# A change to a kernel

A Trainium2 kernel in raw Bass. Each change is traced through the code before it is run; then its result is given, and at the end why.

## The inputs

From the reference program:

~~~python
D_MODEL = 1024
BATCH = 1
SEQ = 1024
DEPTH = 2
CTX_LEN = 256
GRID_W = 64
CHUNK = 128
Q_BLOCK = 128
W_A = D_MODEL // 4
A_HEADS = 4
A_HEAD_DIM = W_A // A_HEADS
W_B = D_MODEL // 4
POOL_WINDOWS = (2, 4, 8, 16)
B_GROUP = W_B // len(POOL_WINDOWS)
V_DIM = 64
W_C = D_MODEL // 2
MLA_HEADS = W_C // V_DIM
QK_NOPE = 64
QK_ROPE = 32
QK_HEAD = QK_NOPE + QK_ROPE
Q_RANK = 256
KV_RANK = 128
D_MIX = W_A + W_B + W_C
SPLIT_POINTS = (2 * W_A, 2 * W_A + W_B, 2 * W_A + W_B + Q_RANK, 2 * W_A + W_B + Q_RANK + KV_RANK)
D_IN = 2 * W_A + W_B + Q_RANK + KV_RANK + QK_ROPE
D_FF = -(-8 * D_MODEL // (3 * 256)) * 256
ROPE_BASE = 10000.0
EPS = 1e-6
N_MOD = 6
kernel_name = "hybrid_parallel_groups_dit_block"
_drawn_inputs = setup_inputs
def setup_inputs(seed: int = 0) -> dict:
    key = jax.random.key(seed)
    ks = jax.random.split(key, 28)
    f32 = jnp.float32
    def nrm(k, shape, scale):
        return jax.random.normal(k, shape, f32) * scale
    def gain(k, shape):
        return 1.0 + 0.02 * jax.random.normal(k, shape, f32)
    L = DEPTH
    return {
        "x": nrm(ks[0], (BATCH, SEQ, D_MODEL), 1.0),
        "c": nrm(ks[1], (BATCH, D_MODEL), 1.0),
        "ctx": nrm(ks[2], (BATCH, CTX_LEN, D_MODEL), 1.0),
        "c_ctx": nrm(ks[3], (D_MODEL,), 1.0),
        "norm1_g": gain(ks[4], (L, D_MODEL)),
        "norm2_g": gain(ks[5], (L, D_MODEL)),
        "w_ada": nrm(ks[6], (L, D_MODEL, N_MOD * D_MODEL), 0.5 * D_MODEL ** -0.5),
        "b_ada": nrm(ks[7], (L, N_MOD * D_MODEL), 0.02),
        "w_in": nrm(ks[8], (L, D_MODEL, D_IN), D_MODEL ** -0.5),
        "sgu_norm_g": gain(ks[9], (L, W_A)),
        "w_spatial": nrm(ks[10], (L, A_HEADS, CHUNK, CHUNK), CHUNK ** -0.5),
        "b_spatial": gain(ks[11], (L, A_HEADS, CHUNK)),
        "w_pool": nrm(ks[12], (L, len(POOL_WINDOWS), B_GROUP, B_GROUP), B_GROUP ** -0.5),
        "pool_scale": gain(ks[13], (L, W_B)),
        "q_a_norm_g": gain(ks[14], (L, Q_RANK)),
        "w_q_b": nrm(ks[15], (L, Q_RANK, MLA_HEADS * QK_HEAD), Q_RANK ** -0.5),
        "kv_a_norm_g": gain(ks[16], (L, KV_RANK)),
        "w_kv_b": nrm(ks[17], (L, KV_RANK, MLA_HEADS * (QK_NOPE + V_DIM)), KV_RANK ** -0.5),
        "q_norm_g": gain(ks[18], (L, QK_HEAD)),
        "k_norm_g": gain(ks[19], (L, QK_HEAD)),
        "w_out": nrm(ks[20], (L, D_MIX, D_MODEL), D_MIX ** -0.5),
        "w_gate_up": nrm(ks[21], (L, D_MODEL, 2 * D_FF), D_MODEL ** -0.5),
        "w_down": nrm(ks[22], (L, D_FF, D_MODEL), D_FF ** -0.5),
    }
def setup_inputs(seed=0):
    import zlib
    import numpy as np
    out = dict(_drawn_inputs(seed))
    spreads = {}
    factors = {'ctx': 8.0,
     'c_ctx': 3.38,
     'norm1_g': 8.0,
     'norm2_g': 27.691,
     'sgu_norm_g': 66.336,
     'b_spatial': 69.834,
     'pool_scale': 54.044,
     'q_a_norm_g': 43.526,
     'kv_a_norm_g': 50.246,
     'q_norm_g': 43.25,
     'k_norm_g': 41.374}
    for name, (base, spread) in spreads.items():
        noise = np.random.default_rng([zlib.crc32(name.encode()), seed]).standard_normal(out[name].shape)
        drawn = base * np.exp(spread * noise) if base else spread * noise
        out[name] = __import__('jax').numpy.asarray(drawn.astype(out[name].dtype))
    for name, factor in factors.items():
        out[name] = (out[name] * factor).astype(out[name].dtype)
    return out
~~~

## The kernel

This version passes the check below. Parts that the changes do not touch are left out, as marked.

~~~python
import math
from contextlib import ExitStack
import concourse.bass as bass
from concourse import mybir
F32 = mybir.dt.float32
F32R = mybir.dt.float32r
ALU = mybir.AluOpType
ACT = mybir.ActivationFunctionType
AX = mybir.AxisListType
P = 128
DM = 1024
KT = DM // P
CTX = 256
SEQ = 1024
NTOK = CTX + SEQ
DEPTH = 2
HEADS = 8
# ... lines 18 to 23 left out
WINDOWS = (2, 4, 8, 16)
HALO = max(WINDOWS) // 2
EPS = 1e-6
SCALE = QKD ** -0.5
BLOCKS = ((0, CTX), (CTX, 512), (CTX + 512, 512))
NMAX = 512
# ... lines 30 to 46 left out
N_ST = 4
ADA_W = 512
ADA_K = 4
ADA_M = 6 * DM // ADA_W
N_ADA = 4
ADA_N = ADA_M * KT // ADA_K
def full(l, b):
    return not (l == DEPTH - 1 and b == 0)
def layer_blocks(l):
    return [b for b in range(len(BLOCKS)) if full(l, b)]
class Count:
    def __init__(self, nc, ctx, known):
        self.nc, self.ctx, self.known = nc, ctx, known
        self.sems, self.total, self.value = {}, {}, {}
    def sem(self, name):
        if name not in self.sems:
            self.sems[name] = self.ctx.enter_context(self.nc.semaphore(name))
            self.total[name] = 0
        return self.sems[name]
    def inc(self, name, key=None, by=1):
        s = self.sem(name)
        self.total[name] += by
        self.value[name, key] = name, self.total[name]
        return s, by
    def alias(self, name, key, of):
        self.value[name, key] = of, self.total[of]
# ... lines 73 to 78 left out
    def at(self, name, key=None, plus=0):
        of, value = self.known.get((name, key), (name, 1))
        return self.sem(of), value + plus
def build(nc, t_in, known):
    ctx = ExitStack()
    with ctx:
        C = Count(nc, ctx, known)
        inc, at = C.inc, C.at
# ... lines 87 to 97 left out
        ones = sb("ones", [P, P])
        half = sb("half", [P, 1])
        t32 = sb("t32", [P, 2, NMAX])
        silu_c = sb("silu_c", [P, 2, KT, 2])
        diag = sb("diag", [P, NMAX])
        flag = sb("flag", [P, 8])
        nst = sb("nst", [P, 8])
        trig = sb("trig", [P, SEQ // P, 2, ROPE // 2])
        var, ssum = t32[:, 0, :], t32[:, 1, :]
        psum = ctx.enter_context(nc.psum_tensor("psum", [P, 8, 512], F32))
        qk_scr = nc.dram_tensor("qk_scr", [DEPTH, 2, HEADS, QKD, 2, NTOK], F32).ap()
        v_scr = nc.dram_tensor("v_scr", [DEPTH, HEADS, NTOK, 2 * VD], F32).ap()
        y_scr = nc.dram_tensor("y_scr", [DEPTH, DM, NTOK], F32).ap()
        b_scr = nc.dram_tensor("b_scr", [DEPTH, 2, P, NTOK], F32).ap()
# ... lines 112 to 123 stand in the diff
            ("yraw_place", [P, KT, NMAX], F32), ("ada_raw", [P, N_ADA, ADA_K, ADA_W], F32), ("ada_row", [2, 2, ADA_W], F32)])
        (nrm_t, wqkv_hi, wqkv_lo, pq_hi, pq_lo, u_sb, v_sb, vtok, kr_sb, qk, qk_sq, v_st, st_qk, mixo, yst,
         stat, krt) = overlay([
             ("nrm_t", [P, 4, NMAX], F32), ("wqkv_hi", [P, 2 * NQ + NKV], F32R), ("wqkv_lo", [P, 2 * NQ + NKV], F32R),
             ("pq_hi", [P, 3, NMAX], F32R), ("pq_lo", [P, 3, NMAX], F32R),
             ("u_sb", [P, 2, NMAX], F32), ("v_sb", [P, 2, NMAX], F32),
             ("vtok", [P, 4, 256], F32), ("kr_sb", [P, NMAX], F32),
             ("qk", [P, 2, 2, HEADS, QKD], F32), ("qk_sq", [P, 2, HEADS, QKD], F32),
             ("v_st", [P, 2, HEADS, 2, VD], F32R), ("st_qk", [QKD, N_ST, 2, 256], F32R),
             ("mixo", [P, 2, 256], F32), ("yst", [P, 2, NMAX], F32),
# ... lines 134 to 142 stand in the diff
        sg, gu32 = fnrm_t[:, 0:2, :], fnrm_t[:, 2:4, :]
        def pcol(name, a=0, b=None):
            s, e = PRM[name]
            return prm[:, s + a:(s + b if b is not None else e)]
        block = ctx.enter_context(nc.Block())
        start, stream = {}, []
        for l in range(DEPTH):
            for b in range(len(BLOCKS)):
                start["p1", l, b] = len(stream)
                stream += [(l, c) for c in P1_CHUNKS[full(l, b)]]
# ... lines 153 to 162 left out
        def t_groups(nk):
            return [(k, min(4, nk - k)) for k in range(0, nk, 4)]
# ... lines 165 to 192 left out
        def tok_products(l, b, s, t):
            return ([("q", 0), ("q", 1)] if full(l, b) else []) + [("kv", 0), ("kv", 1)]
# ... lines 195 to 198 left out
                    for _t in range(dict(sub_tiles(BLOCKS[_x[1]][1]))[_x[2]]):
                        tok_seq += [(_l, _x[1], _x[2] + _t) + p for p in tok_products(_l, _x[1], _x[2], _t)]
        def tok_bank(l, b, t, kind, c):
            return 4 + tok_seq.index((l, b, t, kind, c)) % 3
        def norm_next(l, b):
            i = layer_blocks(l).index(b)
# ... lines 205 to 212 stand in the diff
                pe.wait_ge(*at("kr_sb", (pl, pb)))
            else:
                pe.wait_ge(*at("dn_acc_end", (pl, pb)))
        def subs():
            return [(l, x[1], x[2]) for l in range(DEPTH) for x in p1_schedule(l) if x[0] == "tok"]
        def prev_sub_wait(eng, l, b, s, w):
            i = subs().index((l, b, s))
# ... lines 220 to 222 left out
            if w == 1 or full(pl, pb):
                eng.wait_ge(*at("qk_tr", (pl, pb, pss, w, HEADS - 1)))
            if w == 1:
                eng.wait_ge(*at("v_store", (pl, pb, pss)))
        def head_seq():
            return [(l, b, s, w, h) for l, b, s in subs() for w in ((0, 1) if full(l, b) else (1,)) for h in range(HEADS)]
        def prev_head_wait(eng, l, b, s, w, hd):
            i = head_seq().index((l, b, s, w, hd))
            if i >= N_ST:
                eng.wait_ge(*at(f"qk_store{hd % N_ST}", head_seq()[i - N_ST]))
        def att_plan(l):
            st, tg = [], []
            for hd in range(HEADS):
                for i, (col, nk) in enumerate(steps(l)):
                    st.append((hd, i, col, nk))
            out = []
            for g, (hd, i, col, nk) in enumerate(st):
                grp = []
                for k0, n in t_groups(nk):
                    grp.append((len(tg), k0, n))
                    tg.append((g, k0, n))
                out.append(grp)
            return st, out
        psum_flat = psum[:, :, :].rearrange("p a n -> p (a n)")
        def scores(g, nk):
            at0 = (g % 2) * NTOK
            return psum_flat[:, at0:at0 + nk * P]
        def score_parts(g, nk):
            cuts = (0, 512, 1024, NTOK) if g % 2 == 0 else (0, 256, 768, NTOK)
            parts = [(a, min(b, nk * P) - a) for a, b in zip(cuts, cuts[1:]) if a < nk * P]
            return parts if g % 2 == 0 else parts[1:] + parts[:1]
        def t_of(l, g):
            return g - 3 if 0 <= g - 3 < len(att_plan(l)[0]) else None
# ... lines 256 to 261 stand in the diff
            st, groups = att_plan(l)
            G = len(st)
            npair = len(steps(l)) // 2
            for g in range(att_iterations(l)):
                q = t_of(l, g)
                def t_hi(tg, k0, n):
                    act.wait_ge(*at("t_mm", (l, tg)))
                    if k0 == 0 and q // 2 >= 2:
                        act.wait_ge(*at("pv_mm", (l,) + divmod(q // 2 - 2, npair)))
                    if k0 == 0 and q // 2 < 2:
                        act.wait_ge(*at("att_free", l))
                    act.activation(pt_hi[:, (q // 2) % 2, k0:k0 + n, (q % 2) * P:(q % 2) * P + P],
                                   psum[:, 5 + tg % 2, 0:n * P].rearrange("p (k n) -> p k n", n=P), ACT.Copy)\
                       .then_inc(*inc("t_hi", (l, tg)))
                ts = groups[q] if q is not None else []
                if ts:
                    t_hi(*ts[0])
                e = g - 1
                if 0 <= e < G:
                    hd, i, col, nk = st[e]
                    act.wait_ge(*at("amax", (l, e)))
                    if e >= 4:
                        act.wait_ge(*at("t_mm", (l, groups[e - 4][-1][0])))
                    act.activation(prob[:, e % 4, 0:nk * P], scores(e, nk), ACT.Exp, bias=amax[:, 1, e % 4:e % 4 + 1], scale=SCALE,
# ... lines 286 to 291 stand in the diff
                    if pr >= 2:
                        act.wait_ge(*at("yc", (l,) + divmod(pr - 2, npair)))
                    act.activation(yc_lo[:, pr % 2, :], psum[VD:2 * VD, 7, 0:256], ACT.Copy)\
                       .then_inc(*inc("yc_lo", (l,) + divmod(pr, npair)))
        @block.sync
        def _(sp):
            sp.dma_start(silu_c[:, 0], t_in["c"]).then_inc(*inc("c_in", by=16))
            sp.dma_start(ident[:, :], t_in["ident"]).then_inc(*inc("consts", by=16))
            sp.dma_start(trig[:, :, :, :], t_in["trig"]).then_inc(*inc("consts", by=16))
            sp.dma_start(ada_p[:, :, :], t_in["ada_p"]).then_inc(*inc("consts", by=16))
            sp.dma_start(prm[:, :], t_in["prm"][0]).then_inc(*inc("prm", 0, 16))
            def load_ada(j):
                if j >= N_ADA:
                    sp.wait_ge(*at("ada_mm", j - N_ADA))
                sp.dma_start(ada_raw[:, j % N_ADA], t_in["w_ada"][j // ADA_N, j % ADA_N]).then_inc(*inc(f"ada_in{j % N_ADA}", j, 16))
            for j in range(ADA_N):
                load_ada(j)
                if j == ADA_N // 2:
                    sp.dma_start(X[:, :, :], t_in["x"].rearrange("(k p) n -> p k n", p=P)).then_inc(*inc("x_in", by=16))
            def load_chunks(n0, count):
                for n in range(n0, min(n0 + count, n_chunks)):
# ... lines 313 to 315 left out
                    sp.dma_start(raw[:, n % 2, :], t_in["w"][l, c]).then_inc(*inc(f"w_in{n % 2}", n, 16))
            def load_chunks_loop(n0, turns):
                l, c0 = stream[n0]
                with sp.Fori(0, turns, 1) as i:
                    for j in range(4):
                        src = t_in["w"][l, bass.ds(i * 4 + (c0 + j), 1)].rearrange("o p n -> (o p) n")
                        sp.wait_ge(C.sem("w_lo"), i * 4 + (n0 + j - 1))
                        sp.dma_start(raw[:, (n0 + j) % 2, :], src).then_inc(C.sem(f"w_in{(n0 + j) % 2}"), 16)
                for j in range(2):
                    C.skip(f"w_in{j}", 32 * turns)
# ... lines 326 to 332 stand in the diff
                    sp.wait_ge(*at("ada_mm", ADA_N - 1))
                sp.dma_start(qk[:, :, :, :, :].rearrange("p a b c d -> p (a b c d)")[:, 0:2 * NQ + NKV], t_in["wqkv"][l])\
                  .then_inc(*inc("wqkv_in", l, 16))
                for what, *arg in p1_schedule(l):
                    if what in ("norm", "wqkv", "tok"):
                        continue
                    b = arg[0]
                    c0, T = BLOCKS[b]
                    cs = P1_CHUNKS[full(l, b)]
                    if what == "in":
                        lo, hi = arg[1], min(arg[2], len(cs))
                        load_chunks(start["p1", l, b] + 2 + lo, hi - lo)
                        if hi == N_IN:
                            for i in range(2):
                                sp.wait_ge(*at("b_out", (l, b, i)))
                                sp.dma_start(b_scr[l, i, :, c0:c0 + T], yst[:, i, :T]).then_inc(*inc("b_store", (l, b, i), 16))
                    elif what == "mix":
                        for s, nt in sub_tiles(T):
                            sp.wait_ge(*at("mix_out", (l, b, s, 1)))
                            cs0 = c0 + s * P
                            sp.dma_start(y_scr[l, 0:256, cs0:cs0 + nt * P].rearrange("(i p) n -> p i n", p=P),
                                         mixo[:, :, :nt * P]).then_inc(*inc("ya_store", (l, b, s), 16))
                    elif what == "head":
                        s, nt = arg[1], dict(sub_tiles(T))[arg[1]]
                        cs0 = c0 + s * P
                        sp.wait_ge(*at("v_lo", (l, b, s)))
                        for t in range(nt):
                            sp.dma_start(v_scr[l, :, cs0 + t * P:cs0 + t * P + P, :].rearrange("h p d -> p h d"),
                                         v_st[:, t].rearrange("p h two d -> p h (two d)").bitcast(F32))\
                              .then_inc(*inc("v_store", (l, b, s), 16))
                        for w in ((0, 1) if full(l, b) else (1,)):
                            for hd in range(HEADS):
# ... lines 365 to 388 stand in the diff
                def head_loads(hd, j):
                    one = bass.ds(hd, 1)
                    sp.dma_start(kh[:, j].bitcast(F32), qk_scr[l, 1, one].rearrange("o d s n -> (o d) s n")).then_inc(C.sem(f"kqv{j}"), 16)
                    sp.dma_start(qh[:, j, :, q0:].bitcast(F32), qk_scr[l, 0, one, :, :, q0:].rearrange("o d s n -> (o d) s n")).then_inc(C.sem(f"kqv{j}"), 16)
                    sp.dma_start(vh[:, j].bitcast(F32), v_scr[l, one].rearrange("o (t p) d -> p (o t) d", p=P)).then_inc(C.sem(f"kqv{j}"), 16)
                    C.skip(f"kqv{j}", 48)
                def yc_store(hd, j, pr):
                    col = steps(l)[2 * pr][0]
                    sp.dma_start(y_scr[l, 2 * 256 + hd * VD:2 * 256 + hd * VD + VD, col:col + 256] if isinstance(hd, int) else
                                 y_scr[l].rearrange("(h d) n -> h d n", d=VD)[bass.ds(hd + HEADS, 1), :, col:col + 256]
# ... lines 399 to 410 stand in the diff
                        sp.wait_ge(*at("pv_mm", (l, hd, npair - 1)))
                        head_loads(hd + 2, hd % 2)
                for b in layer_blocks(l):
                    c0, T = BLOCKS[b]
                    n0 = start["out", l, b]
# ... lines 416 to 421 stand in the diff
                      .then_inc(*inc("y_in", (l, b), 16))
                    for m in range(KT):
                        load_chunks(n0 + 2 + m, 1)
                        if l == 0:
                            load_ada(ADA_N + layer_blocks(l).index(b) * KT + m)
                for b in layer_blocks(l):
# ... lines 428 to 431 left out
                    if l == DEPTH - 1:
                        c0, T = BLOCKS[b]
                        sp.wait_ge(*at("dn_acc_end", (l, b)))
                        sp.dma_start(t_in["out"][:, c0 - CTX:c0 - CTX + T].rearrange("(k p) n -> p k n", p=P),
                                     X[:, :, c0:c0 + T]).then_inc(*inc("out", by=16))
# ... lines 437 to 445 left out
        def split_hi(act, n):
# ... lines 447 to 452 left out
            act.activation(w_hi[:, slot, :], raw[:, slot, :], ACT.Copy).then_inc(*inc("w_hi", n))
# ... lines 454 to 460 left out
        def split_hi_loop(act, n0, i, per, j, last):
# ... lines 462 to 464 left out
            act.activation(w_hi[:, n % 2, :], raw[:, n % 2, :], ACT.Copy).then_inc(C.sem("w_hi"), 1)
# ... lines 466 to 472 left out
        def _(act):
            def norm_piece(l, which, b, piece, under=None):
                c0, T = BLOCKS[b]
# ... lines 476 to 517 left out
            def in_chunk(l, b, i):
                c0, T = BLOCKS[b]
# ... lines 520 to 522 left out
                src = psum[:, i % 2, :T]
# ... lines 524 to 544 left out
                elif c == 9:
                    act.activation(kr_sb[:, :T], src, ACT.Copy).then_inc(*inc("in_free", (kb, i)))
# ... lines 547 to 554 left out
            def tok(l, b, s):
# ... lines 556 to 558 left out
                for t in range(nt):
                    for kind, c in tok_products(l, b, s, t):
# ... lines 561 to 565 left out
                        if kind == "q":
                            act.activation(qk[:, 0, t, 4 * c:4 * c + 4].rearrange("p h d -> p (h d)"), psum[:, bank, 0:384],
                                           ACT.Copy, scale=stat[:, 16 + s + t:17 + s + t]).then_inc(*inc("tok_act", key))
                        else:
                            src = psum[:, bank, :].rearrange("p (h d) -> p h d", d=P)
# ... lines 571 to 576 left out
                act.activation(krt[:, :nt, :], psum[:, 3, 0:nt * P].rearrange("p (t d) -> p t d", d=P)[:, :, P - ROPE:P],
                               ACT.Copy).then_inc(*inc("krt", (l, b, s)))
# ... lines 579 to 605 left out
            for l in range(DEPTH):
# ... lines 607 to 610 left out
                for what, *arg in p1_schedule(l):
                    if what == "norm":
                        norm(l, 0, arg[0])
                    elif what == "wqkv":
                        act.wait_ge(*at("wqkv_in", l))
                        act.activation(wqkv_hi[:, :], qk_flat, ACT.Copy).then_inc(*inc("wqkv_hi", l))
                    elif what == "in":
                        for i in range(arg[1], min(arg[2], len(P1_CHUNKS[full(l, arg[0])]))):
# ... lines 619 to 633 stand in the diff
                    n0 = start["out", l, b]
                    act.wait_ge(*at("y_in", (l, b)))
                    act.wait_ge(C.sem("w_used"), n0)
                    for k in range(KT):
                        act.activation(h_hi[:, k, :T], yraw[:, k, :T], ACT.Copy).then_inc(*inc("y_hi", (l, b, k)))
                    for m in range(KT):
                        split_hi(act, n0 + m + 2)
                        if l == 0:
                            j = layer_blocks(l).index(b) * KT + m
# ... lines 643 to 646 left out
                for b in layer_blocks(l):
                    c0, T = BLOCKS[b]
# ... lines 649 to 655 left out
                    with act.Fori(0, FT // 2, 1) as i:
                        for j in range(2):
# ... lines 658 to 663 left out
                            act.activation(gu_hi[:, bass.ds(i * 2 + j, 1), :T].rearrange("p o n -> p (o n)"),
                                           gu32[:, j, :T], ACT.Copy).then_inc(C.sem("gu_hi"), 1)
                    C.skip("sg", FT); C.skip("gu_hi", FT); C.skip("w_hi", 2 * FT)
                    n1 = n0 + 2 * FT
                    nxt = norm_next(l, b)
# ... lines 669 to 675 left out
        def _(dve):
            dve.memset(ones[:, :], 1.0).then_inc(*inc("ones"))
            dve.memset(half[:, :], -0.5).then_inc(*inc("ones"))
            dve.memset(flag[:, 0:1], 0.0).then_inc(C.sem("gu_lo"), 2)
            C.skip("gu_lo", 2)
            dve.memset(flag[:, 1:2], 0.0).then_inc(C.sem("gu32"), 2)
            C.skip("gu32", 2)
            dve.memset(flag[:, 2:3], 0.0).then_inc(C.sem("sg"), 2)
            def ada_end(l):
# ... lines 685 to 690 left out
                for which in range(2):
                    ng = ada_p[:, l, 8 * which:8 * which + 8]
                    dve.scalar_tensor_tensor(gain[:, l, which], mod[:, l, 24 * which + 8:24 * which + 16, :], 1.0,
                                             ng.unsqueeze(2).to_broadcast([P, KT, 2]), ALU.add, ALU.mult).then_inc(*inc("mod", l))
# ... lines 695 to 698 left out
            def norm_piece(l, which, b, piece):
                c0, T = BLOCKS[b]
# ... lines 701 to 729 left out
            def in_chunk(l, b, i):
                c0, T = BLOCKS[b]
# ... lines 732 to 746 left out
            def mix(l, b):
# ... lines 748 to 757 left out
                for s, nt in sub_tiles(T):
                    if s or (l, b) > (0, 0):
                        prev = (l, b, s - 2) if s else at_prev(l, b) + (sub_tiles(BLOCKS[at_prev(l, b)[1]][1])[-1][0],)
# ... lines 761 to 772 left out
            def tok(l, b, s):
                nt = dict(sub_tiles(BLOCKS[b][1]))[s]
                for t in range(nt):
                    for c in range(2):
                        key = (l, b, s + t, "kv", c)
                        dve.wait_ge(*at("tok_act", key))
                        src = psum[:, tok_bank(*key), :].rearrange("p (h d) -> p h d", d=P)
# ... lines 780 to 810 left out
            for l in range(DEPTH):
# ... lines 812 to 825 left out
                st, groups = att_plan(l)
                G, npair = len(st), len(steps(l)) // 2
                for g in range(att_iterations(l)):
                    e, q = g - 1, t_of(l, g)
                    if 0 <= e < G:
                        hd, i, col, nk = st[e]
# ... lines 832 to 840 left out
                    pr, pv_part = pv_of(l, g - 1)
# ... lines 842 to 847 left out
                    def t_lo(tg, k0, n):
# ... lines 849 to 852 left out
                    ts = groups[q] if q is not None else []
# ... lines 854 to 862 left out
                for b in layer_blocks(l):
                    c0, T = BLOCKS[b]
# ... lines 865 to 878 left out
                for b in layer_blocks(l):
                    c0, T = BLOCKS[b]
# ... lines 881 to 903 left out
                    nxt = norm_next(l, b)
                    pieces = {1: "sum0", 3: "sum1", 5: "var", 7: "diag"} | {9 + k: str(k) for k in range(KT + 1)}
                    for j in range(3 * KT):
                        split_lo(dve, n1 + j + 2)
                        m = j // 3
                        if j % 3 == 2:
                            dve.wait_ge(C.sem("w_used"), n1 + 3 * m + 3)
                            dve.scalar_tensor_tensor(X[:, m, c0:c0 + T], psum[:, m % 4, :T], mod[:, l, 40 + m, s:s + 1],
                                                     X[:, m, c0:c0 + T], ALU.mult, ALU.add).then_inc(*inc("dn_acc", (l, b, m)))
# ... lines 913 to 916 left out
        def _(pool):
            def norm(l, which, b):
                nt, key = BLOCKS[b][1] // P, (l, which, b)
                pool.wait_ge(*at("norm_var", key))
                pool.tensor_tensor(nst[:, 4:4 + nt], nst[:, 0:nt], half[:, 0:1].to_broadcast([P, nt]), ALU.pow).then_inc(*inc("norm_r", key))
            def small_pow(dst, src, n, name, key):
                pool.tensor_tensor(stat[:, dst:dst + n], stat[:, src:src + n], half[:, 0:1].to_broadcast([P, n]), ALU.pow).then_inc(*inc(name, key))
# ... lines 924 to 940 left out
            def head(l, b, s):
# ... lines 942 to 951 left out
                for w in ws:
# ... lines 953 to 956 left out
                    pool.tensor_tensor(rope, rope, g, ALU.mult).then_inc(*inc("qk_gain", k2))
# ... lines 958 to 962 left out
                    pool.tensor_tensor(tt[0], x[0], cs[0], ALU.mult)
                    pool.tensor_tensor(tt[1], x[1], cs[1], ALU.mult)
                    pool.tensor_tensor(tt[2], x[0], cs[1], ALU.mult)
                    pool.tensor_tensor(tt[3], x[1], cs[0], ALU.mult).then_inc(*inc("rot", k2))
                    pool.wait_ge(*at("rot", k2))
                    pool.tensor_tensor(x[0], tt[0], tt[1], ALU.subtract)
                    pool.tensor_tensor(x[1], tt[2], tt[3], ALU.add).then_inc(*inc("qk_done", k2))
            pool.wait_ge(*at("ones"))
            for l in range(DEPTH):
                for what, *arg in p1_schedule(l):
                    if what == "norm":
# ... lines 974 to 1028 stand in the diff
                    norm(l + 1, 0, 0)
        @block.tensor
        def _(pe):
            def three(out, wh, wl, hh, hl, first, last, inc_last=None):
                pe.matmul(out, wh, hh, start=first, stop=False)
                pe.matmul(out, wh, hl, start=False, stop=False)
# ... lines 1035 to 1042 left out
            def norm_bc(l, which, b):
                T, key = BLOCKS[b][1], (l, which, b)
                pe.wait_ge(*at("norm_diag", key))
                pe.matmul(psum[:, 7, :T], ones[:, :], diag[:, :T], start=True, stop=True).then_inc(*inc("norm_bc", key))
            def ada_unit(j):
                m, kh = divmod(j, KT // ADA_K)
# ... lines 1049 to 1055 left out
            def ada_transpose(m):
                pe.wait_ge(*at("ada_row", m))
                for i in range(ADA_W // P):
                    col = 2 * ((m % ADA_M) * (ADA_W // P) + i)
# ... lines 1060 to 1088 left out
            def mix(l, b):
# ... lines 1090 to 1106 left out
                for s, nt in sub_tiles(T):
# ... lines 1108 to 1110 left out
                    for t in range(nt):
                        for hd in range(4):
                            rows = slice(64 * (hd % 2), 64 * (hd % 2) + 64)
# ... lines 1114 to 1116 left out
            def tok(l, b, s):
# ... lines 1118 to 1124 left out
                for t in range(nt):
                    ts = slice((s + t) * P, (s + t + 1) * P)
# ... lines 1127 to 1150 left out
            def head(l, b, s):
                nt = dict(sub_tiles(BLOCKS[b][1]))[s]
                ws = (0, 1) if full(l, b) else (1,)
                for w in ws:
                    pe.wait_ge(*(at("qk_done", (l, b, s, w)) if b else at("hd_n", (l, b, s, w))))
                    for hd in range(HEADS):
                        if hd >= 2:
                            pe.wait_ge(*at("qk_lo", (l, b, s, w, hd - 2)))
                        elif w == 1 and len(ws) == 2:
                            pe.wait_ge(*at("qk_lo", (l, b, s, 0, HEADS - 2 + hd)))
# ... lines 1161 to 1176 left out
            pe.wait_ge(*at("ones"))
            for l in range(DEPTH):
                if l == 0:
                    pe.wait_ge(*at("mod", 0))
                for what, *arg in p1_schedule(l):
                    if what == "norm":
                        norm_stat(l, 0, arg[0])
                        norm_bc(l, 0, arg[0])
                    elif what == "in":
                        for i in range(arg[1], min(arg[2], len(P1_CHUNKS[full(l, arg[0])]))):
# ... lines 1187 to 1214 stand in the diff
                        x.then_inc(*inc("t_mm", (l, tg)))
                    def s_part(hd, i, col, nk, part):
                        j = hd % 2
                        k0, w = score_parts(g, nk)[part]
                        if part == 0:
                            if i == 0:
# ... lines 1221 to 1223 left out
                        if part == len(score_parts(g, nk)) - 1 and g >= 1:
                            pe.wait_ge(*at("exp", (l, g - 1)))
                        kc, qc = slice(k0, k0 + w), slice(col, col + P)
                        return three(scores(g, nk)[:, kc], qh[:, j, 0, qc], qh[:, j, 1, qc], kh[:, j, 0, kc], kh[:, j, 1, kc], True, True)
                    ts = groups[t_of(l, g)] if t_of(l, g) is not None else []
                    n_parts = len(score_parts(g, st[g][3])) if g < G else 0
                    for part in range(3):
                        if part < len(ts):
                            t_group(t_of(l, g), *ts[part])
                        if part < n_parts:
# ... lines 1234 to 1239 stand in the diff
                        nk = steps(l)[2 * pi][1]
                        if pv_part == 0:
                            pe.wait_ge(*at("t_lo", (l, groups[2 * pr + 1][-1][0])))
                            if pr >= 1:
                                pe.wait_ge(*at("yc", (l,) + divmod(pr - 1, npair)))
                        out = psum[:, 7, 0:256]
                        for k in range(pv_part * nk // 2, (pv_part + 1) * nk // 2):
                            pe.matmul(out, vh[:, hq % 2, k, :], pt_hi[:, pr % 2, k, :], start=(k == 0), stop=False)
                            x = pe.matmul(out, vh[:, hq % 2, k, :], pt_lo[:, pr % 2, k, :], start=False, stop=(k == nk - 1))
                        if pv_part == 1:
                            x.then_inc(*inc("pv_mm", (l, hq, pi)))
                for b in layer_blocks(l):
                    c0, T = BLOCKS[b]
                    n0 = start["out", l, b]
                    for m in range(KT):
# ... lines 1255 to 1260 left out
                        else:
                            pe.wait_ge(*at("yc", (l, HEADS - 1, npair - 1)))
# ... lines 1263 to 1275 left out
                for b in layer_blocks(l):
                    c0, T = BLOCKS[b]
# ... lines 1278 to 1283 left out
                    prev = layer_blocks(l).index(b)
                    pe.wait_ge(*(at("out_acc", (l, layer_blocks(l)[-1], KT - 1)) if prev == 0 else
# ... lines 1286 to 1303 left out
                    nxt = norm_next(l, b)
                    for m in range(KT):
                        k0 = 0
# ... lines 1307 to 1323 left out
def kernel(**inputs):
# ... lines 1325 to 1337 left out
    for l in range(DEPTH):
# ... lines 1339 to 1344 left out
        for m in range(KT):
            k0 = 0
# ... lines 1347 to 1369 left out
    row, col = np.divmod(np.arange(SEQ), 64)
# ... lines 1371 to 1381 left out
    def program(known):
        nc = bacc.Bacc("TRN2", target_bir_lowering=False, num_devices=1)
        t_in = {k: nc.dram_tensor(f"in_{k}", v.shape, mb.dt.from_np(v.dtype), kind="ExternalInput").ap() for k, v in arrays.items()}
        t_in["out"] = nc.dram_tensor("out_0", (DM, SEQ), F32, kind="ExternalOutput").ap()
        return nc, build(nc, t_in, known)
    _, counts = program({})
    nc, _ = program(counts.value)
    r = run(nc, [{f"in_{k}": v for k, v in arrays.items()}], core_ids=[0])
    return np.ascontiguousarray(r.results[0]["out_0"].T)[None]
~~~

## The check

Each version is built for the chip and then run in the instruction-level simulator with its race detector on. The run must end, and the outputs must be finite and agree with the reference within bounds. A version can fail by a data race, a semaphore race, a deadlock, NaN or inf, wrong values, a read of memory that it has not written, or a refusal by the build. The simulator fills memory that was never written with NaN and refuses most reads of bytes that still belong to an earlier tile. The race detector takes semaphore waits and drains, with what follows from them, as order. Queue order serves between TensorE's matmuls and transposes, except in the row-tile case below; on another engine it does not order a compute instruction's write after an earlier compute instruction's read, whatever the distance. It also counts as data races, when nothing orders them, two engines on one PSUM bank and 32-partition quadrant, reads included; two matmuls from different row tiles of one tiling mode into one bank and quadrant; and two Pool instructions in which different Q7 cores both read or both write the same 16 partitions, the cores being counted from each operand's start partition. A wait on an engine's compute instruction covers its earlier compute instructions. Most reads of SBUF or PSUM bytes last written under another tensor's name are refused, padding included.

## Change 1, to the kernel above

~~~diff
--- before.py
+++ after.py
@@ -112,12 +112,14 @@
         def overlay(specs):
             with ExitStack() as st:
                 return [st.enter_context(nc.sbuf_tensor(n, s, d)) for n, s, d in specs]
-        kh, qh, vh, prob, pt_hi, pt_lo, yc, yc_lo, amax, den = overlay([
+        kh, qh, vh, prob, pt_hi, pt_lo, yc, yc_lo, amax, den, pz, ps2, ps4 = overlay([
             ("kh", [QKD, 2, 2, NTOK], F32R), ("qh", [QKD, 2, 2, NTOK], F32R),
             ("vh", [P, 2, NTOK // P, 2 * VD], F32R), ("prob", [P, 4, NTOK], F32),
             ("pt_hi", [P, 2, NTOK // P, 256], F32R), ("pt_lo", [P, 2, NTOK // P, 256], F32R),
             ("yc", [VD, 2, 256], F32), ("yc_lo", [VD, 2, 256], F32),
-            ("amax", [P, 2, 4], F32), ("den", [P, 2, 4], F32)])
+            ("amax", [P, 2, 4], F32), ("den", [P, 2, 4], F32),
+            ("pz", [P, SEQ + 2 * HALO], F32), ("ps2", [P, SEQ + 2 * HALO], F32), ("ps4", [P, SEQ + 2 * HALO], F32)])
+        pinv = t32[:, :, :].rearrange("p a n -> p (a n)")
         h_hi = sb("h_hi", [P, KT, NMAX], F32R)
         h_lo = sb("h_lo", [P, KT, NMAX], F32R)
         _, ada_raw, ada_row = overlay([
@@ -134,9 +136,6 @@
              ("stat", [P, 256], F32), ("krt", [P, 2, ROPE], F32)])
         pq32 = nrm_t
         pq_sq = qk_sq[:, :, :, :].rearrange("p t h d -> p (t h d)")[:, 0:3 * NMAX].rearrange("p (j n) -> p j n", n=NMAX)
-        pz, ps2, ps4, pinv, pd = overlay([
-            ("pz", [P, 2, SEQ + 2 * HALO], F32), ("ps2", [P, SEQ + 2 * HALO], F32),
-            ("ps4", [P, SEQ + 2 * HALO], F32), ("pinv", [P, 2, SEQ], F32), ("pd", [P, 2, SEQ], F32)])
         yraw, = overlay([("yraw", [P, KT, NMAX], F32)])
         fnrm_t, gu_hi, gu_lo = overlay([
             ("fnrm_t", [P, 4, NMAX], F32), ("gu_hi", [P, FT, NMAX], F32R), ("gu_lo", [P, FT, NMAX], F32R)])
@@ -205,8 +204,23 @@
             if i + 1 < len(layer_blocks(l)):
                 return l, 1, layer_blocks(l)[i + 1]
             return (l + 1, 0, 0) if l + 1 < DEPTH else None
-        def pool_seq(l):
-            return [(l, g, i, q) for g, L in enumerate((CTX, SEQ)) if g or full(l, 0) for i in range(2) for q in range(0, L, NMAX)]
+        def pool_jobs(l):
+            return [(g, i) for g in ((0, 1) if full(l, 0) else (1,)) for i in range(2)]
+        JOB_AT = lambda k: 4 + 13 * k
+        POOL_OPS = (6, 8)
+        def pool_ops(l, g):
+            return [(j, g - JOB_AT(k)) for k, j in enumerate(pool_jobs(l)) if 0 <= g - JOB_AT(k) < POOL_OPS[j[1]]]
+        def pool_product(l, it):
+            for k, (g, i) in enumerate(pool_jobs(l)):
+                q = it - JOB_AT(k) - POOL_OPS[i]
+                if 0 <= q * NMAX < (CTX, SEQ)[g] and q >= 0:
+                    return g, i, q * NMAX
+            return None
+        def pool_prev(l, g, i):
+            k = pool_jobs(l).index((g, i))
+            return pool_jobs(l)[k - 1] if k else None
+        def last_q(g):
+            return ((CTX, SEQ)[g] - 1) // NMAX * NMAX
         def prev_banks(pe, l, b):
             pl, pb = (l, b - 1) if b else (l - 1, len(BLOCKS) - 1)
             if b:
@@ -256,6 +270,8 @@
         def pv_of(l, g):
             pr, half = divmod(g - 5, 2)
             return (pr, half) if 0 <= pr < len(att_plan(l)[0]) // 2 else (None, None)
+        def pool_bank(l, g):
+            return 5 + sum(len(t_groups(nk)) for _, _, _, nk in att_plan(l)[0][:g - 2]) % 2
         def att_iterations(l):
             return len(att_plan(l)[0]) + 6
         def att_act(act, l):
@@ -286,6 +302,12 @@
                                    accum_out=den[:, 0, e % 4:e % 4 + 1]).then_inc(*inc("exp", (l, e)))
                 for x in ts[1:]:
                     t_hi(*x)
+                job = pool_product(l, g)
+                if job:
+                    w = min(NMAX, (CTX, SEQ)[job[0]])
+                    act.wait_ge(*at("pool_mm", (l,) + job))
+                    act.activation(ps4[:, HALO + job[2]:HALO + job[2] + w], psum[:, pool_bank(l, g), :w], ACT.Copy,
+                                   scale=pcol("pscale", job[1], job[1] + 1)).then_inc(*inc("pool_out", (l,) + job))
                 pr, pv_part = pv_of(l, g)
                 if pv_part == 1:
                     act.wait_ge(*at("pv_mm", (l,) + divmod(pr, npair)))
@@ -326,7 +348,7 @@
             load_chunks(0, 2)
             for l in range(DEPTH):
                 if l:
-                    sp.wait_ge(*at("att_free", l - 1))
+                    sp.wait_ge(*at("pool_out", (l - 1, 1, 1, last_q(1))))
                     sp.dma_start(prm[:, :], t_in["prm"][l]).then_inc(*inc("prm", l, 16))
                     sp.wait_ge(C.sem("w_used"), start["p1", l, 0])
                 else:
@@ -365,24 +387,10 @@
                                 sp.wait_ge(*at("qk_lo", (l, b, s, w, hd)))
                                 sp.dma_start(qk_scr[l, w, hd, :, :, cs0:cs0 + nt * P], st_qk[:, hd % N_ST, :, :nt * P].bitcast(F32))\
                                   .then_inc(*inc(f"qk_store{hd % N_ST}", (l, b, s, w, hd), 16))
-                for g, (c0, L) in enumerate(((0, CTX), (CTX, SEQ))):
-                    if g == 0 and not full(l, 0):
-                        continue
-                    sp.wait_ge(*at("b_store", (l, min(g * 2, 2), 1)))
-                    sp.wait_ge(*at("pool_edge", (l, g)))
-                    sp.dma_start(pz[:, :, HALO:HALO + L], b_scr[l, :, :, c0:c0 + L].rearrange("i p n -> p i n"))\
-                      .then_inc(*inc("pz_in", (l, g), 16))
-                    sp.dma_start(pinv[:, :, :L], t_in["inv_lat" if g else "inv_ctx"]).then_inc(*inc("pinv_in", (l, g), 16))
-                    for i in range(2):
-                        for q in range(0, L, NMAX):
-                            w = min(NMAX, L - q)
-                            sp.wait_ge(*at("pool_out", (l, g, i, q)))
-                            sp.dma_start(y_scr[l, 256 + i * P:256 + i * P + P, c0 + q:c0 + q + w], pd[:, i, q:q + w])\
-                              .then_inc(*inc("yb_store", (l, g, i, q), 16))
                 for j in range(N_ST):
                     sp.wait_ge(*at(f"qk_store{j}", (l, 2, 2, 1, HEADS - N_ST + j)))
                 sp.wait_ge(*at("v_store", (l, 2, 2)))
-                sp.wait_ge(*at("yb_store", (l, 1, 1, SEQ - NMAX)))
+                sp.wait_ge(*at("b_store", (l, 2, 1)))
                 sp.wait_ge(*at("ya_store", (l, 2, 2)))
                 q0 = 0 if l < DEPTH - 1 else CTX
                 npair = len(steps(l)) // 2
@@ -399,12 +407,31 @@
                                  .rearrange("o d n -> (o d) n"), yc[:, (j * npair + pr) % 2])\
                       .then_inc(C.sem(f"yc_store{(j * npair + pr) % 2}"), 16)
                     C.skip(f"yc_store{(j * npair + pr) % 2}", 16)
+                def pool_moves(it):
+                    for k, (g, i) in enumerate(pool_jobs(l)):
+                        c0, L = ((0, CTX), (CTX, SEQ))[g]
+                        if it == (JOB_AT(k) - 4 if k else 0):
+                            if k:
+                                sp.wait_ge(*at("pool_d", (l,) + pool_jobs(l)[k - 1]))
+                            sp.wait_ge(*at("b_store", (l, min(g * 2, 2), 1)))
+                            sp.dma_start(pz[:, HALO:HALO + L], b_scr[l, i, :, c0:c0 + L]).then_inc(*inc("pz_in", (l, g, i), 16))
+                            sp.dma_start(pinv[:, :L], t_in["inv_lat" if g else "inv_ctx"][:, i]).then_inc(*inc("pinv_in", (l, g, i), 16))
+                    job = pool_product(l, it)
+                    if job:
+                        g, i, q = job
+                        c0, w = (0, CTX)[g] + q, min(NMAX, (CTX, SEQ)[g])
+                        sp.wait_ge(*at("pool_out", (l,) + job))
+                        sp.dma_start(y_scr[l, 256 + i * P:256 + i * P + P, c0:c0 + w], ps4[:, HALO + q:HALO + q + w])\
+                          .then_inc(*inc("yb_store", (l,) + job, 16))
                 C.now("kqv0", ("att", l)); C.now("kqv1", ("att", l))
                 C.now("yc_store0", ("att", l)); C.now("yc_store1", ("att", l))
                 head_loads(0, 0)
                 head_loads(1, 1)
                 for hd in range(HEADS):
                     for pr in range(npair):
+                        p = hd * npair + pr
+                        for it in range(0 if p == 0 else 2 * p + 5, 2 * p + 7):
+                            pool_moves(it)
                         sp.wait_ge(*at("yc", (l, hd, pr)))
                         yc_store(hd, hd % 2, pr)
                     if hd + 2 < HEADS:
@@ -416,6 +443,7 @@
                     if b == layer_blocks(l)[0]:
                         for j in range(2):
                             sp.wait_ge(C.sem(f"yc_store{j}"), C.total[f"yc_store{j}"])
+                        sp.wait_ge(*at("yb_store", (l, 1, 1, last_q(1))))
                     else:
                         sp.wait_ge(*at("y_lo", (l, b - 1, KT - 1)))
                     sp.dma_start(yraw[:, :, :T], y_scr[l, :, c0:c0 + T].rearrange("(k p) n -> p k n", p=P))\
@@ -619,15 +647,6 @@
                             in_chunk(l, arg[0], i)
                     else:
                         {"mix": mix, "tok": tok, "head": head}[what](l, *arg)
-                for g, (c0, L) in enumerate(((0, CTX), (CTX, SEQ))):
-                    if g == 0 and not full(l, 0):
-                        continue
-                    for i in range(2):
-                        for q in range(0, L, NMAX):
-                            w = min(NMAX, L - q)
-                            act.wait_ge(*at("pool_mm", (l, g, i, q)))
-                            act.activation(pd[:, i, q:q + w], psum[:, (i * 2 + q // NMAX) % 2, :w], ACT.Copy,
-                                           scale=pcol("pscale", i, i + 1)).then_inc(*inc("pool_out", (l, g, i, q)))
                 att_act(act, l)
                 for b in layer_blocks(l):
                     c0, T = BLOCKS[b]
@@ -974,55 +993,57 @@
                         norm(l, 0, arg[0])
                     elif what in ("mix", "tok", "head"):
                         {"mix": mix, "tok": tok, "head": head}[what](l, *arg)
-                for g, (c0, L) in enumerate(((0, CTX), (CTX, SEQ))):
-                    if g == 0 and not full(l, 0):
-                        continue
-                    if g == 0 or not full(l, 0):
-                        for j in range(N_ST):
-                            pool.wait_ge(*at(f"qk_store{j}", (l, 2, 2, 1, HEADS - N_ST + j)))
-                        pool.wait_ge(*at("v_store", (l, 2, 2)))
-                        pool.wait_ge(*at("ya_store", (l, 2, 2)))
-                        pool.wait_ge(*at("b_store", (l, 2, 1)))
+                for j in range(N_ST):
+                    pool.wait_ge(*at(f"qk_store{j}", (l, 2, 2, 1, HEADS - N_ST + j)))
+                pool.wait_ge(*at("v_store", (l, 2, 2)))
+                pool.wait_ge(*at("ya_store", (l, 2, 2)))
+                pool.wait_ge(*at("b_store", (l, 2, 1)))
+                pool.tensor_copy(flag[:, 4:5], half[:, 0:1]).then_inc(*inc("att_free", l))
+                def pool_op(job, n):
+                    g, i = job
+                    L, prev = (CTX, SEQ)[g], pool_prev(l, g, i)
+                    W2 = L + 2 * HALO
+                    def window(dst, src, lo, hi, a, b):
+                        return pool.tensor_tensor(dst[:, lo:hi], src[:, lo + a:hi + a], src[:, lo + b:hi + b], ALU.add)
+                    if n == 0:
+                        if i == 0:
+                            if prev:
+                                pool.wait_ge(*at("pool_d", (l,) + prev))
+                            pool.memset(pz[:, 0:HALO], 0.0).then_inc(*inc("pool_edge", (l, g)))
+                            pool.memset(pz[:, HALO + L:W2], 0.0).then_inc(*inc("pool_edge", (l, g)))
+                        pool.wait_ge(*at("pz_in", (l, g, i)))
+                        pool.wait_ge(*at("pinv_in", (l, g, i)))
+                        pool.wait_ge(*at("pool_edge", (l, g)))
+                        if prev:
+                            pool.wait_ge(*at("yb_store", (l,) + prev + (last_q(prev[0]),)))
                     else:
-                        pool.wait_ge(*at("yb_store", (l, 0, 1, 0)))
-                    pool.memset(pz[:, :, 0:HALO], 0.0).then_inc(*inc("pool_edge", (l, g)))
-                    pool.memset(pz[:, :, HALO + L:2 * HALO + L], 0.0).then_inc(*inc("pool_edge", (l, g)))
-                    pool.wait_ge(*at("pz_in", (l, g)))
-                    pool.wait_ge(*at("pinv_in", (l, g)))
-                    pool.wait_ge(*at("pool_edge", (l, g)))
-                    W2 = L + 2 * HALO
-                    def step(dst, src, d, lo, hi, parts=slice(None)):
-                        up = 0 if d == 0 else d
-                        pool.tensor_tensor(dst[parts, lo:hi], src[parts, lo - max(d, 1):hi - max(d, 1)], src[parts, lo + up:hi + up],
-                                           ALU.add).then_inc(*inc("win", (l, g)))
-                        pool.wait_ge(C.sem("win"), C.total["win"])
-                    def means(i, parts, ssrc):
-                        pool.tensor_tensor(pd[parts, i, :L], ssrc[parts, HALO:HALO + L], pinv[parts, i, :L], ALU.mult)\
-                            .then_inc(*inc("win", (l, g)))
-                        pool.wait_ge(C.sem("win"), C.total["win"])
-                        pool.tensor_tensor(pd[parts, i, :L], pd[parts, i, :L], pz[parts, i, HALO:HALO + L], ALU.subtract)\
-                            .then_inc(*inc("pool_d", (l, g, i)))
-                        pool.wait_ge(C.sem("pool_d"), C.total["pool_d"])
-                    lower, upper = slice(0, 64), slice(64, 128)
-                    step(ps2, pz[:, 0, :], 0, 1, W2)
-                    step(ps4, ps2, 1, 2, W2 - 1)
-                    means(0, lower, ps2)
-                    means(0, upper, ps4)
-                    step(ps2, pz[:, 1, :], 0, 1, W2)
-                    step(ps4, ps2, 1, 2, W2 - 1)
-                    step(ps2, ps4, 2, 4, W2 - 3)
-                    means(1, lower, ps2)
-                    step(ps4, ps2, 4, 8, W2 - 8)
-                    means(1, upper, ps4)
-                C.alias("pool_done", l, "pool_d")
+                        pool.wait_ge(*at("win", (l, g, i, n - 1)))
+                    windows = [(ps2, pz, 1, W2, -1, 0), (ps4, ps2, 2, W2 - 1, -1, 1),
+                               (ps2, ps4, 4, W2 - 3, -2, 2), (ps4, ps2, 8, W2 - 8, -4, 4)][:2 + 2 * i]
+                    halves = ((slice(0, 64), ps2), (slice(64, 128), ps4))
+                    if n < len(windows):
+                        x = window(*windows[n])
+                    elif n < len(windows) + 2:
+                        rows, src = halves[n - len(windows)]
+                        x = pool.tensor_tensor(src[rows, HALO:HALO + L], src[rows, HALO:HALO + L], pinv[rows, :L], ALU.mult)
+                    else:
+                        rows, src = halves[n - len(windows) - 2]
+                        x = pool.tensor_tensor(ps2[rows, HALO:HALO + L], src[rows, HALO:HALO + L], pz[rows, HALO:HALO + L], ALU.subtract)
+                    x.then_inc(*inc("win", (l, g, i, n)))
+                    if n == POOL_OPS[i] - 1:
+                        C.alias("pool_d", (l, g, i), "win")
                 st, groups = att_plan(l)
-                pool.wait_ge(*at("yb_store", (l, 1, 1, SEQ - NMAX)))
-                pool.wait_ge(*at("ones"))
-                pool.tensor_copy(flag[:, 4:5], half[:, 0:1]).then_inc(*inc("att_free", l))
-                for g, (hd, i, col, nk) in enumerate(st):
-                    pool.wait_ge(*at("rden", (l, g)))
-                    pool.tensor_tensor(prob[:, g % 4, 0:nk * P], prob[:, g % 4, 0:nk * P],
-                                       den[:, 1, g % 4:g % 4 + 1].to_broadcast([P, nk * P]), ALU.mult).then_inc(*inc("pn", (l, g)))
+                for g in range(att_iterations(l)):
+                    if g < len(st):
+                        hd, i, col, nk = st[g]
+                        pool.wait_ge(*at("rden", (l, g)))
+                        for job, n in pool_ops(l, g - 1):
+                            pool.wait_ge(*at("win", (l,) + job + (n,)))
+                        pool.tensor_tensor(prob[:, g % 4, 0:nk * P], prob[:, g % 4, 0:nk * P],
+                                           den[:, 1, g % 4:g % 4 + 1].to_broadcast([P, nk * P]), ALU.mult).then_inc(*inc("pn", (l, g)))
+                    for job, n in pool_ops(l, g):
+                        pool.wait_ge(*at("pn", (l, g)))
+                        pool_op(job, n)
                 for b in layer_blocks(l):
                     norm(l, 1, b)
                 if l + 1 < DEPTH:
@@ -1187,28 +1208,17 @@
                             in_chunk(l, arg[0], i)
                     elif what != "wqkv":
                         {"mix": mix, "tok": tok, "head": head}[what](l, *arg)
-                for g, (c0, L) in enumerate(((0, CTX), (CTX, SEQ))):
-                    if g == 0 and not full(l, 0):
-                        continue
-                    for i in range(2):
-                        pe.wait_ge(*at("pool_d", (l, g, i)))
-                        for q in range(0, L, NMAX):
-                            w = min(NMAX, L - q)
-                            if i or q or (g and full(l, 0)):
-                                prev = pool_seq(l)[pool_seq(l).index((l, g, i, q)) - 1]
-                                pe.wait_ge(*at("pool_out", prev))
-                            pe.matmul(psum[:, (i * 2 + q // NMAX) % 2, :w], pcol("wpool", i * P, i * P + P), pd[:, i, q:q + w],
-                                      start=True, stop=True).then_inc(*inc("pool_mm", (l, g, i, q)))
                 st, groups = att_plan(l)
                 G, per = len(st), len(steps(l))
                 npair = per // 2
-                pe.wait_ge(*at("pool_out", pool_seq(l)[-1]))
                 for g in range(att_iterations(l)):
                     def t_group(q, tg, k0, n):
                         if k0 == 0:
                             pe.wait_ge(*at("pn", (l, q)))
                         if tg >= 2:
                             pe.wait_ge(*at("t_lo", (l, tg - 2)))
+                        if k0 == 0 and pool_product(l, g - 1):
+                            pe.wait_ge(*at("pool_out", (l,) + pool_product(l, g - 1)))
                         for k in range(n):
                             x = pe.transpose(psum[:, 5 + tg % 2, k * P:(k + 1) * P], prob[:, q % 4, (k0 + k) * P:(k0 + k + 1) * P],
                                              ident[:, :])
@@ -1234,6 +1244,13 @@
                             x = s_part(*st[g], part)
                             if part == n_parts - 1:
                                 x.then_inc(*inc("s_mm", (l, g)))
+                    job = pool_product(l, g)
+                    if job:
+                        w, nxt = min(NMAX, (CTX, SEQ)[job[0]]), ts[-1][0] + 1
+                        pe.wait_ge(*at("pool_d", (l,) + job[:2]))
+                        pe.wait_ge(*at("t_lo", (l, nxt - 2)))
+                        pe.matmul(psum[:, pool_bank(l, g), :w], pcol("wpool", job[1] * P, job[1] * P + P),
+                                  ps2[:, HALO + job[2]:HALO + job[2] + w], start=True, stop=True).then_inc(*inc("pool_mm", (l,) + job))
                     pr, pv_part = pv_of(l, g)
                     if pr is not None:
                         hq, pi = divmod(pr, npair)
~~~

### Trace

1. Hunks in order.
   - The overlay gains `pz`, `ps2`, `ps4` (4160 B each) behind `den`; `pinv` becomes a view of `t32`; the old pz/pd overlay goes.
   - `pool_jobs`, `JOB_AT`, `pool_ops` and `pool_product` spread pooling over attention iterations. `pool_bank` picks bank 5 or 6.
   - ACT: `pool_out` moves into `att_act` and writes `ps4`.
   - SP: the `prm` wait changes, the pool loads and stores become `pool_moves`, and `y_in` waits for `yb_store`.
   - Pool: `att_free` comes earlier and one `pool_op` runs per iteration. PE: the old products go, and new ones share the transpose banks.

2. Space. `overlay` closes its stack, so `h_hi`/`h_lo` (32768 B) start where `kh` starts, and later overlays start 32768 B above. The attention overlay is 20480+20480+10240+20480+20480+20480+2048+2048+32+32 = 116800, plus 12480 = 129280. The FFN overlay ends at 32768+8192+2·45056 = 131072. The maximum does not grow.

3. What do the new bytes alias? `pz..ps4` lie at 116800..129280, which is 84032..96512 in the phase-1 overlay: `st_qk`, `mixo`, `yst` and the first 64 columns of `stat`. Pool waits for `qk_store`, `v_store`, `ya_store` and `b_store` before anything there. SP waits for the same four before its first `pz_in`. `stat` values feed the stored q, k, v and mix results, so those stores follow their readers.

4. `pinv` on `t32`. The width is 2·512 = 1024 = SEQ. Norm statistics of block 2 precede its projections, hence `b_store (l,2,1)`, which SP has passed. After attention a norm writes `t32` only after output products, which need `y_in`; `y_in` now waits for `yb_store (l,1,1,512)`. The tensor name is the same throughout.

5. Window arithmetic, L=256, W2=272. Op 0 reads `pz[0:271]` and `pz[1:272]`; edges 0:8 and 264:272 are memset, 8:264 is loaded. Op 1 writes `ps4[2:271]` from `ps2[1:270]` and `[3:272]`. Op 2 writes `ps2[4:269]` from `ps4[2:267]`, `[6:271]`. Op 3 writes `ps4[8:264]` from `ps2[4:260]`, `[12:268]`. All are written first. For i=0 the lower rows take window 2 and the upper rows window 4; for i=1 they take 8 and 16. The products with `pinv` are in place, and the subtractions put all 128 rows in `ps2`. Op counts are 2+4=6 and 4+4=8, equal to `POOL_OPS`.

6. Could Q7 cores conflict? Ops on rows 64..127 count cores from their start partition. Each op n>0 waits for `win n-1`; each op waits for `pn(g)`; `pn(g+1)` waits for the `win` of g. Jobs at 4, 17, 30, 43 never overlap. The memsets cover all partitions with matching cores. Closed.

7. Buffer reuse. The next job's op 0 writes `ps2` after `yb_store` of the previous job's last q. That store follows `pool_out`, which follows `pool_mm`, so PE's read of `ps2` and the DMA's read of `ps4` are over. The next `pz_in`/`pinv_in` waits for `pool_d`. New-group edge memsets wait for it too; i=1 keeps the edges of i=0 at the same L. `pool_d` is an alias of `win`'s total at the last op, made after the `inc`.

8. Banks. Product at g=10: q=7 for the transposes. `pool_bank` sums groups of steps 0..7, which is `nxt`, so it is the bank of the next group. The wait `t_lo nxt-2` covers that bank's last ACT and DVE readers. At g=11 the first `t_group` waits for `pool_out` of g=10. For products at 36 and 37, any return to 36's bank comes after that wait. Scores use flat columns 0..2559, banks 0..4; PV uses bank 7. No meeting.

9. The removed PE wait on the last `pool_out`: what protects banks 0..4 at g=0? The printed `if i == 0` branch has its lines left out, but the scores consume `kh`/`qh`, whose loads SP issues after the four store waits. All phase-1 PSUM readers feed those stores. `pt_hi` still waits for `att_free`, and `prob` and `amax` come behind the first scores.

10. Deadlock at g=10? PE waits for `pool_d` of job 0, Pool op 5 at g=9, behind `pn(9)`, `rden(9)`, `exp(9)`. Those need `s_mm(9)` and the transposes PE issued before the job. ACT issues `exp(9)` and every `t_hi` of iteration 10 before waiting for `pool_mm`. No cycle is seen; most DVE lines are left out.

11. SP order. p=0 runs moves 0..6, p=1 runs 7,8, p=2 runs 9,10, p=10 runs 25,26, p=23 runs 51,52. The wait on `pool_out` at it=10 precedes `yc` p=2, while DVE at iteration 10 has needed at most the store of an earlier pair. At it=25 (layer 0) PE works on head 2, loaded after p=4; head 3 is loaded after p=9. At 51,52 head 5 was loaded after p=19. Layer 1: products 10, 11, 25, 26; at 26 head 3 was loaded after p=7. Pool at g=17 needs `pz_in` from it=13 (p=4), behind `yc` p=3 from DVE iteration 13. At g=43 it needs it=39 (p=17), behind `yc` p=16. All come earlier.

12. Semaphores. The two in-flight `yb_store` DMAs (q=0, 512) share one, and the Trainium skill's page on DMA warns that a partial count can be filled by the later one. The only waits are on the total after the last q, so both must land. `pz_in` and `pinv_in` have one load in flight each.

13. `prm` for layer 1 is loaded after `pool_out (0,1,1,512)`, behind PE's last `wpool` read and ACT's last `pscale` read. Pool passed `ones` at its start, so `half` is written. GpSimd touches no PSUM here, as the Trainium skill's PSUM page demands; ACT evacuates as fp32.

14. The removed alias `pool_done` has no printed reader. If a left-out line waited on it, it would hang; nothing printed shows one.

15. Weighing: no fault is found. The riskiest access is the pool product in bank 5/6 between transposes, closed by `pe.wait_ge(*at("t_lo", (l, nxt - 2)))` and the `pool_out` wait in `t_group`. The forecast is a pass.

Verdict before the run: it passes the check (chance of passing: 84 in 100).

### Result

The version passed the check.

## Why change 1 passed

A near version failed with a data race:

~~~text
RaceCondition: Serialization hazard (Pool instruction with Q7 core 4 reading SBUF partitions 64-79 then Pool instruction with Q7 core 0 reading SBUF partitions 64-79): the earlier instruction is Pool instruction #109 and engine Pool is only synchronized with Pool instructions through #108 when the current instruction issues; two Q7 cores both reading, or both writing, the same 16 SBUF partitions at the same time can corrupt data and hang the Pool engine (seen on trn2 hardware). Make the Pool engine wait for the earlier instruction's completion before it issues the current one.
Earlier instruction:
[cut]
~~~

From that version to this one:

~~~diff
--- before.py
+++ after.py
@@ -1038,7 +1038,10 @@
                         hd, i, col, nk = st[g]
                         pool.wait_ge(*at("rden", (l, g)))
+                        for job, n in pool_ops(l, g - 1):
+                            pool.wait_ge(*at("win", (l,) + job + (n,)))
                         pool.tensor_tensor(prob[:, g % 4, 0:nk * P], prob[:, g % 4, 0:nk * P],
                                            den[:, 1, g % 4:g % 4 + 1].to_broadcast([P, nk * P]), ALU.mult).then_inc(*inc("pn", (l, g)))
                     for job, n in pool_ops(l, g):
+                        pool.wait_ge(*at("pn", (l, g)))
                         pool_op(job, n)
                 for b in layer_blocks(l):
~~~

The place that could most easily have broken is the Pool queue. Each `pool_op` is interleaved with the full 128-partition multiply on `prob`. Some pooling operations use `slice(64, 128)`, and the settled rule counts their cores from the operand's start partition. Core 0 therefore reads partitions 64-79 there, while core 4 reads those same partitions in the `prob` multiply. The buffers are different, but the partitions are the same, and queue order does not separate two Pool instructions.

Two waits keep it right. `pool.wait_ge(*at("pn", (l, g)))` finishes the multiply before `pool_op`. `pool.wait_ge(*at("win", (l,) + job + (n,)))` finishes the previous iteration's pooling operation before the next multiply.

The near version lacks exactly these two. Its message names core 4 and then core 0, both reading partitions 64-79, with Pool synchronized through #108 but not #109. The pair is likely the `prob` multiply followed by an upper-half pooling operation, the direction that the `pn` wait closes. The opposite direction, which the `win` wait closes, is not named by the message. The deciding rule is stated by the message and by the check, and the hazard is real on trn2.

The trace in hindsight. The forecast was right. Step 6 decided it: it counted the cores of rows 64..127 from their start partition and named both waits, `pn(g)` before an operation and `win` before the next multiply. Step 15 ranked the PSUM bank 5/6 product as riskiest, while the near version broke at the place of step 6. Steps 9, 10 and 11 rested partly on left-out lines: the `if i == 0` waits and most DVE lines. Step 14 relied on no left-out reader of `pool_done`. For the simulator, the pass settles these doubts about order, deadlock and the removed alias; it settles nothing about the chip.

To carry over. When half-partition Pool instructions are interleaved with full-partition ones, count the Q7 cores of each operand from its start partition and look for a completion wait in both directions, even where the buffers differ.
